# A change to a kernel

A Trainium2 kernel in raw Bass. Each change is traced through the code before it is run; then its result is given, and at the end why.

## The inputs

From the reference program:

~~~python
D_MODEL = 2048
BATCH = 1
SEQ = 512
DEPTH = 1
GRID_W = 64
ROPE_THETA = 10000.0
Q_BLOCK = 128
RMS_EPS = 1e-6
MLA_HEADS = 8
MLA_Q_RANK = 512
MLA_KV_RANK = 256
MLA_NOPE_DIM = 128
MLA_ROPE_DIM = 64
MLA_V_DIM = 128
GQA_HEADS = 8
GQA_KV_HEADS = 2
GQA_HEAD_DIM = 128
GQA_GROUP = GQA_HEADS // GQA_KV_HEADS
N_EXPERTS = 16
EC_CAPACITY = 2
EXPERT_FF = 1024
IN_WIDTHS = (
    MLA_Q_RANK,
    MLA_KV_RANK,
    MLA_ROPE_DIM,
    GQA_HEADS * GQA_HEAD_DIM,
    GQA_KV_HEADS * GQA_HEAD_DIM,
    GQA_KV_HEADS * GQA_HEAD_DIM,
    D_MODEL,
    D_MODEL,
)
IN_COLS = sum(IN_WIDTHS)
IN_SPLITS = tuple(int(s) for s in np.cumsum(IN_WIDTHS)[:-1])
kernel_name = "hybrid_mla_gqa_axial_ec_moe_encoder"
_drawn_inputs = setup_inputs
def setup_inputs(seed: int = 0) -> dict:
    key = jax.random.key(seed)
    ks = jax.random.split(key, 24)
    f32 = jnp.float32
    L = DEPTH
    def w(k, shape, fan_in):
        return jax.random.normal(k, shape, f32) * (fan_in ** -0.5)
    def gain(k, shape):
        return 1.0 + 0.02 * jax.random.normal(k, shape, f32)
    return {
        "x": jax.random.normal(ks[0], (BATCH, SEQ, D_MODEL), f32),
        "c": jax.random.normal(ks[1], (BATCH, D_MODEL), f32),
        "w_ada": w(ks[2], (L, D_MODEL, 6 * D_MODEL), D_MODEL),
        "b_ada": 0.02 * jax.random.normal(ks[3], (L, 6 * D_MODEL), f32),
        "g_mix": gain(ks[4], (L, D_MODEL)),
        "w_in": w(ks[5], (L, D_MODEL, IN_COLS), D_MODEL),
        "g_cq": gain(ks[6], (L, MLA_Q_RANK)),
        "g_ckv": gain(ks[7], (L, MLA_KV_RANK)),
        "w_uq": w(ks[8], (L, MLA_Q_RANK, MLA_HEADS * (MLA_NOPE_DIM + MLA_ROPE_DIM)), MLA_Q_RANK),
        "w_ukv": w(ks[9], (L, MLA_KV_RANK, MLA_HEADS * (MLA_NOPE_DIM + MLA_V_DIM)), MLA_KV_RANK),
        "g_qn": gain(ks[10], (L, GQA_HEAD_DIM)),
        "g_kn": gain(ks[11], (L, GQA_HEAD_DIM)),
        "w_br_a": w(ks[12], (L, MLA_HEADS * MLA_V_DIM, D_MODEL), MLA_HEADS * MLA_V_DIM),
        "w_br_b": w(ks[13], (L, GQA_HEADS * GQA_HEAD_DIM, D_MODEL), GQA_HEADS * GQA_HEAD_DIM),
        "w_out": w(ks[14], (L, D_MODEL, D_MODEL), D_MODEL),
        "g_ffn": gain(ks[15], (L, D_MODEL)),
        "w_router": w(ks[16], (L, D_MODEL, N_EXPERTS), D_MODEL),
        "w_e_gate": w(ks[17], (L, N_EXPERTS, D_MODEL, EXPERT_FF), D_MODEL),
        "w_e_up": w(ks[18], (L, N_EXPERTS, D_MODEL, EXPERT_FF), D_MODEL),
        "w_e_down": w(ks[19], (L, N_EXPERTS, EXPERT_FF, D_MODEL), EXPERT_FF),
        "g_final": gain(ks[20], (D_MODEL,)),
    }
def setup_inputs(seed=0):
    import zlib
    import numpy as np
    out = dict(_drawn_inputs(seed))
    spreads = {}
    factors = {'g_mix': 6.085,
     'g_cq': 8.0,
     'g_ckv': 8.0,
     'g_qn': 8.0,
     'g_kn': 7.905,
     'g_ffn': 2.917,
     'g_final': 2.875}
    for name, (base, spread) in spreads.items():
        noise = np.random.default_rng([zlib.crc32(name.encode()), seed]).standard_normal(out[name].shape)
        drawn = base * np.exp(spread * noise) if base else spread * noise
        out[name] = __import__('jax').numpy.asarray(drawn.astype(out[name].dtype))
    for name, factor in factors.items():
        out[name] = (out[name] * factor).astype(out[name].dtype)
    return out
~~~

## The kernel

This version passes the check below. Parts that the changes do not touch are left out, as marked.

~~~python
import math
from contextlib import ExitStack
import numpy as np
import concourse.bass as bass
from concourse import mybir
P = 128
D = 2048
S = 512
T = S // P
KD = D // P
QR, KVR, ROPE, DH = 512, 256, 64, 128
HM, HG, KVG = 8, 8, 2
# ... lines 13 to 16 left out
W = 512
EPS = 1e-6
# ... lines 19 to 21 left out
ADA_W, NADA = 1024, 4
ADA_BLOCKS = 6 * D // ADA_W
ADA_FIRST = 4
AHEAD = 5
ADA_AT = [(0, 1), (2, 3, 4), (5, 6, 7), (8, 9), (10, 11), (12, 13), (14, 15), ()]
# ... lines 27 to 33 stand in the diff
N_EXP = N_OUT + 32
G_Z, G_GATE = 0, 20
# ... lines 36 to 40 left out
QUERY = [8, 9, 10, 11, 13, 14, 15, 16]
ROWS = 4
KG = KD // ROWS
DJ = ROWS // 2
STEPS = KD // 2
# ... lines 46 to 51 stand in the diff
    half = ROPE // 2
    freqs = (np.float32(10000.0) ** (-np.arange(half, dtype=np.float32) / np.float32(half))).astype(np.float32)
# ... lines 54 to 59 left out
    cc, sc = tables(t % 64)
# ... lines 61 to 73 left out
def encoder_block(nc, x, c, w_ada, b_ada, g_mix, w_in, g_cq, g_ckv, w_uq, w_ukv, g_qn, g_kn,
# ... lines 75 to 79 left out
    x_v = x[0].rearrange("(t p) d -> p t d", p=P)
    out_v = out[0].rearrange("(t p) d -> p t d", p=P)
    w_ada_v = w_ada[0].rearrange("(k p) n -> p k n", p=P)
# ... lines 83 to 95 left out
    with ctx:
        KB = 1024
# ... lines 98 to 106 left out
        def at(region, offset, name, shape, dt=F32):
            size = 4 * math.prod(shape[1:])
            assert offset + size <= sizes[region], (name, offset, size)
            return nc.alloc_sbuf_tensor_at(name, shape, dt, offset=base[region] + offset)
# ... lines 111 to 113 left out
        ada_tile = at("ada", 0, "ada_tile", [P, NADA, ADA_W])
        ada_acc = at("ada", 16 * KB, "ada_acc", [P, ADA_W])
        ada_cols = at("A", 70 * KB, "ada_cols", [P, ADA_W])
        sil32 = at("ada", 16 * KB, "sil32", [P, KD, 32])
        zeros = at("ada", 18 * KB, "zeros", [P, W])
        sh_tile = at("B", 13 * KB, "sh_tile", [P, 4, ADA_W])
        sh_tiles = [sh_tile[:, i, :] for i in range(4)] + [ada_tile[:, i, :] for i in range(NADA)]
        sh_acc = [at("B", (29 + 4 * i) * KB, f"sh_acc{i}", [P, ADA_W]) for i in range(2)]
        sc_rows = at("B", 0, "sc_rows", [P, W])
# ... lines 123 to 140 left out
        first_scale = at("A", 0, "first_scale", [P, 8, ADA_W])
# ... lines 142 to 167 left out
        res = [at("A", 8 * i * KB, f"res{i}", [P, D]) for i in (0, 1, 6, 7)]
        def in_ring(c):
            return c - sum(o < c for o in ONCE)
        def expert_slot(p, c):
            if not (isinstance(p, int) and p == 0):
                return (c + 8) % NSLOT
            return NSLOT + ONCE.index(c) if c in ONCE else in_ring(c) % NSLOT
        def expert_full(p, c):
# ... lines 176 to 182 stand in the diff
        def wide_full(p, m):
            n = wide_slot(m)
            count = 16 * USES * p + 16 * ((m + 4) // 6)
            return [(e_full[2 * n + i], count) for i in range(2 if n == 5 else 1)]
# ... lines 187 to 189 left out
        x_sb = at("B", 0, "x_sb", [P, T, D])
        zc = at("B", 0, "zc", [P, T, LAT])
# ... lines 192 to 233 left out
        def small(name, shape, dt=F32):
            o = small_at[0]
            small_at[0] += (4 * math.prod(shape[1:]) + 31) // 32 * 32
            return at("small", o, name, shape, dt)
        ident = small("ident", [P, P])
        iota = small("iota", [P, 64])
        qtab = small("qtab", [P, S])
# ... lines 241 to 247 stand in the diff
        rstd = small("rstd", [P, 16])
        unused = small("unused", [P, 1])
        ssq2 = small("ssq2", [P, T, 4])
        zssq = small("zssq", [P, 16, T])
        zr = small("zr", [P, 16, T])
        eps_c = small("eps_c", [P, 1])
        nmax = small("nmax", [P, 2, 8])
        rsum = small("rsum", [P, 2, 8])
        aff = small("aff", [P, T, 2 * NE])
        fold4 = small("fold4", [P, NE])
        slots = small("slots", [P, T, NE + 2])
# ... lines 259 to 265 stand in the diff
        def sem(name):
            return ctx.enter_context(nc.semaphore(name))
# ... lines 268 to 274 stand in the diff
        ada_done, ada_col_done, ada_col_ready = sem("ada_done"), sem("ada_col_done"), sem("ada_col_ready")
        act_seq, dve_seq = sem("act_seq"), sem("dve_seq")
        a1_ready = sem("a1_ready")
        std_ready, rstd_ready, xn_ready = sem("std_ready"), sem("rstd_ready"), sem("xn_ready")
        xT_done, xT_act, xT_dve = sem("xT_done"), sem("xT_act"), sem("xT_dve")
        h32_ready, hT_hi_ready, hT_lo_ready = sem("h32_ready"), sem("hT_hi_ready"), sem("hT_lo_ready")
        sh_full = [sem(f"sh_full{i}") for i in range(4)]
        sc_used, sc_rows_ready, sc_col_done, sh_done = sem("sc_used"), sem("sc_rows_ready"), sem("sc_col_done"), sem("sh_done")
# ... lines 283 to 305 left out
        once_full = [sem(f"once_full{i}") for i in range(len(ONCE))]
# ... lines 307 to 312 left out
        scat_done, scat_added = sem("scat_done"), sem("scat_added")
# ... lines 314 to 332 stand in the diff
            if i in (KEYS0, KEYS1):
# ... lines 334 to 346 left out
        def _(sp):
            def load_chunk(n, c, src):
                sp.wait_ge(lo_ready, n + 1)
                width = src.shape[2]
                sp.dma_start(stage[:, c % NSTAGE, :, 0:width], src).then_inc(stage_full[c % NSTAGE], 16)
# ... lines 352 to 385 stand in the diff
                    i, full, _ = shift_slot(m)
                    sp.dma_start(sh_tiles[i], w_ada_v[:, m % KD, ADA_W * (m // KD):ADA_W * (m // KD + 1)]).then_inc(full, 16)
            def load_latent(n):
                c8, col, width = n // 2, QR * (n % 2), (QR, KVW)[n % 2]
                load_chunk(N_Z + n, n, w_in_v[:, 2 * c8:2 * c8 + 2, col:col + width])
# ... lines 391 to 418 stand in the diff
                load_gqa(24 + c8)
                half, u = c8 // 4, c8 % 4
                if c8 < NCOR:
                    sp.wait_ge(hT_lo_ready, 2 * KD)
# ... lines 423 to 443 left out
            def load_tables():
                sp.wait_ge(cor_added, 8)
                for dst, a, b in ((rope_kc, C_KC, C_KS), (rope_ks, C_KS, C_GC)):
                    sp.dma_start(dst[:, :, :], consts[:, a:b].rearrange("p (t f) -> p t f", t=T)).then_inc(tab_in, 16)
                for dst, a, b in ((rope_gc, C_GC, C_GS), (rope_gs, C_GS, C_GS + 256)):
                    sp.dma_start(dst[:, :, :, :], consts[:, a:b].rearrange("p (t h f) -> p t h f", t=T, h=2)).then_inc(tab_in, 16)
# ... lines 450 to 474 left out
            sp.wait_ge(ada_done, NADA + KD * (ADA_BLOCKS - ADA_FIRST))
# ... lines 476 to 497 left out
            sp.dma_start(w_rt[:, :, :].rearrange("p (k j) n -> p k j n", j=ROWS), w_router_v).then_inc(wr_in, 16)
            sp.dma_start(tri[:, :], consts[:, C_TRI:C_END]).then_inc(wr_in, 16)
            for t in range(T):
                sp.wait_ge(m_lo, min(KD, 4 * t + 7))
                sp.dma_start(x1[:, t, :], x_v[:, t, :]).then_inc(x1_in, 16)
# ... lines 503 to 505 left out
            def load_first_chunk(c):
                stage_of, step, e = c // (2 * STEPS), c % (2 * STEPS) // 2, c % 2
                src = (w_gate_v, w_up_v, w_down_v)[stage_of][step // 2][:, e:e + 1, step % 2 * 4 * W:(step % 2 + 1) * 4 * W]
                slot = e_slot[expert_slot(0, c)]
                sp.dma_start(slot[:, :, :].rearrange("p j n -> p (j n)").unsqueeze(1), src).then_inc(expert_full(0, c)[0], 16)
            def load_wide_chunk(p, m):
                stage_of, g, e = m // (2 * KG), m % (2 * KG) // 2, m % 2
                src = (w_gate_v, w_up_v, w_down_v)[stage_of][g][:, ds(2 * p + e, 1), :]
                n = wide_slot(m)
                if n < 5:
                    sp.dma_start(e_wide[n][:, :].unsqueeze(1), src).then_inc(e_full[2 * n], 16)
                else:
                    for i in range(2):
                        slot = e_slot[2 * n + i][:, :, :].rearrange("p j n -> p (j n)").unsqueeze(1)
                        sp.dma_start(slot, src[:, :, i * 4 * W:(i + 1) * 4 * W]).then_inc(e_full[2 * n + i], 16)
            def load_last_chunk(c):
# ... lines 522 to 524 left out
                if step < STEPS // 2:
                    rows = slice(step % 2 * 2, step % 2 * 2 + 2)
                    dst, src = slot[:, :, :], w_down_last_v[step // 2, expert, :, rows, 0:2 * W]
                else:
                    jd, u = 2 + (step - STEPS // 2) // 2, step % 2
                    dst = slot[:, :, :].rearrange("p j (i n) -> p (j i) n", n=W)
                    src = w_down_last_v[u, expert, :, :, jd * W:(jd + 1) * W]
                sp.dma_start(dst, src).then_inc(last_full(c)[0], 16)
# ... lines 533 to 572 left out
        @block.tensor
# ... lines 574 to 585 stand in the diff
                for i in range(8):
                    at_col = (8 // ROWS * (i % ROWS) + i // ROWS if by_rows else i) * P
                    piece = (ada_cols if by_rows else ada_acc)[:, at_col:at_col + P]
                    last = mm(bank[7][:, i:i + 1], piece, ones[:, 0:1], start=True, stop=True)
# ... lines 590 to 592 left out
            def later_columns(r, by_rows=False):
                ada_columns(r - 2, ada_done, KD * (r - ADA_FIRST + 1) + NADA, by_rows=by_rows)
            def dense_block(n0, g0, chunks, k0, act_hi, act_lo, weights_stationary, ready=None, ready_from=0, before=None, free_from=None, end_at=None):
                for cc in range(chunks):
# ... lines 597 to 602 left out
                    for b in range(4):
# ... lines 604 to 606 left out
                        for i, (a, w) in enumerate(passes):
                            if b == 0 and i == 2:
                                pe.wait_ge(lo_ready, n0 + cc + 1 + NSTAGE)
                            for kk in range(2):
                                first = cc == 0 and i == 0 and kk == 0
                                end = cc == (end_at or chunks) - 1 and i == 2 and kk == 1
                                k = 2 * cc + kk + k0
                                if weights_stationary:
                                    last = mm(bank[b][:, :], w[:, s, kk, b * P:(b + 1) * P], a[:, k, :], start=first, stop=end)
                                else:
                                    last = mm(bank[b][:, :], a[:, k, b * P:(b + 1) * P], w[:, s, kk, :], start=first, stop=end)
                        if b == 3:
# ... lines 619 to 647 stand in the diff
                        parts = [(bank[4 + b][:, 0:KVW], 0, KVW)]
# ... lines 649 to 655 stand in the diff
                            end = cc == 7 and i == 2 and kk == 1 and not (second and b < 2)
                            for acc, w0, w1 in parts:
                                last = mm(acc, a[:, 2 * cc + kk, b * P:(b + 1) * P], w[:, s, kk, w0:w1], start=first, stop=end)
                    if b == 3:
                        last.then_inc(chunk_used, 1)
                    elif cc == 7:
                        last.then_inc(acc_done, 1)
            for t in range(T):
                pe.wait_ge(xn_ready, t + 1)
                for i in range(4):
                    if t:
                        pe.wait_ge((xT_act, xT_dve)[i // 2], 2 * (t - 1) + i % 2 + 1)
                    for kk in range(4):
# ... lines 669 to 697 stand in the diff
                    shift_columns(1)
# ... lines 699 to 708 left out
            def correction_rows(cc):
                if cc == 0:
                    pe.wait_ge(cor_rows_ready, 2)
                    for half, b in ((0, 6), (1, 4)):
                        mm(bank[b][:, 0:HALF], ones[:, :], cor_rows[:, half, :], start=True, stop=True).then_inc(cor_done, 1)
# ... lines 714 to 815 left out
            def times_v(a, kt):
# ... lines 817 to 823 left out
                mm(bank[4][:, :], v, pT[:, kt % 2, :], start=kt == 0, stop=kt == 3).then_inc(pv_done, 1)
# ... lines 825 to 1159 left out
            for t in range(T):
                pe.wait_ge(scat_added, 16 * (PAIRS - 1) + 8 + t + 1)
                mm(bank[4 + t][:, :], selT[:, t * P:(t + 1) * P].bitcast(F32), y32[3][:, :], start=True, stop=True).then_inc(scat_done, 1)
        @block.scalar
        def _(act):
            A = nc.scalar.activation
            def hi(n, c, width=W):
                act.wait_ge(stage_full[c % NSTAGE], 2 * (n - c % NSTAGE) + 16)
                act.wait_ge(chunk_used, n + 1)
                A(w_hi[:, c % NSPLIT, :, 0:width], stage[:, c % NSTAGE, :, 0:width], ACT.Copy).then_inc(hi_ready, 1)
# ... lines 1170 to 1177 stand in the diff
                    act.wait_ge(xT_done, 4 * t + i + 1)
                    A(xT[:, 4 * i:4 * i + 4, t * P:(t + 1) * P], bank[i][:, :].rearrange("p (k q) -> p k q", k=4), ACT.Copy).then_inc(xT_act, 1)
            for t in range(T):
                act.wait_ge(x_in[t], 16)
                if t:
                    act.wait_ge(act_seq, t)
                A(junk[:, :], x_sb[:, t, :], ACT.Square, accum_out=ssq[:, t:t + 1]).then_inc(act_seq, 1)
                act.wait_ge(act_seq, t + 1)
                A(rstd[:, t:t + 1], ssq[:, t:t + 1], ACT.Sqrt, bias=eps_c[:, :], scale=1.0 / D).then_inc(std_ready, 1)
# ... lines 1187 to 1198 stand in the diff
                act.wait_ge(hT_lo_ready, k + 1)
                A(xT[:, k, :], xT[:, k, :], ACT.Identity, scale=a1[:, k:k + 1], bias=modcol[:, k:k + 1]).then_inc(h32_ready, 1)
                act.wait_ge(h32_ready, k + 1)
                act.wait_ge(chunk_used, N_Z + k // 2 * 2 + 2 + NSPLIT)
# ... lines 1203 to 1216 stand in the diff
                wait_bank(act, 0, b, N_Z + 15)
                A(zc[:, b, 0:QR], bank[b][:, :], ACT.Copy).then_inc(acc_free, 1)
# ... lines 1219 to 1227 left out
            def latent_squares(col, size, stat, first):
                for t in range(T):
                    act.wait_ge(act_seq, first + t)
                    A(zjunk[:, 0:size], zc[:, t, col:col + size], ACT.Square, accum_out=zssq[:, stat, t:t + 1]).then_inc(act_seq, 1)
# ... lines 1232 to 1260 left out
            def item_hi(i):
                dst, _, gain = transposition(i)
                act.wait_ge(pro_done, i + 1)
                src = bank[5 if i > QUERY[0] else 4 + i % 2][:, :]
                if gain is None:
                    A(dst, src, ACT.Copy).then_inc(pro_hi, 1)
                else:
                    A(dst, src, ACT.Copy, scale=gain).then_inc(pro_hi, 1)
# ... lines 1269 to 1282 left out
            def gate_block(j, first, last_block=False):
                for cc in range(2, 8):
# ... lines 1285 to 1294 left out
                    if first and cc == 6:
# ... lines 1296 to 1298 left out
                        A(zr[:, 13, :], zssq[:, 13, :], ACT.Sqrt, bias=eps_c[:, :], scale=1.0 / KVR).then_inc(zstd_ready, 1)
                for b in range(4):
                    wait_bank(act, G_GATE // 4 + j, b, N_GATE + 8 + 8 * j)
                    act.wait_ge(sig_out[b], 16 * j + 16)
                    A(sig[:, b, :], bank[b][:, :], ACT.Sigmoid).then_inc(acc_free, 1)
# ... lines 1304 to 1420 left out
            A(rstd[:, 8:12], ssq[:, 4:8], ACT.Sqrt, bias=eps_c[:, :], scale=1.0 / D).then_inc(std2_ready, 1)
# ... lines 1422 to 1462 left out
            def final_std(t):
                act.wait_ge(std3_ready, t + 1)
                A(ssq[:, 12 + t:13 + t], ssq[:, 8 + t:9 + t], ACT.Sqrt, bias=eps_c[:, :], scale=1.0 / D).then_inc(rstd3_ready, 1)
            def act_pair(p, first, last_pair):
# ... lines 1467 to 1473 left out
                for j in range(2):
                    A(sg[:, j, :], bank[j][:, :], ACT.Sigmoid).then_inc(sgm_ready, 1)
# ... lines 1476 to 1504 left out
        def _(dve):
            V = nc.vector
            seq = [0]
            def link(ins):
                seq[0] += 1
                ins.then_inc(dve_seq, 1)
                dve.wait_ge(dve_seq, seq[0])
            def lo(n, c, width=W):
                dve.wait_ge(hi_ready, n + 1)
                V.tensor_tensor(w_lo[:, c % NSPLIT, :, 0:width], stage[:, c % NSTAGE, :, 0:width],
                                w_hi[:, c % NSPLIT, :, 0:width].bitcast(F32), ALU.subtract).then_inc(lo_ready, 1)
            dve.sem_inc(lo_ready, NSTAGE)
            dve.sem_inc(ada_done, NADA)
# ... lines 1518 to 1521 left out
            V.memset(ones[:, :], 1.0)
            V.memset(sil32[:, :, :], 0.0)
# ... lines 1524 to 1541 stand in the diff
                    V.tensor_copy(xT[:, 4 * i:4 * i + 4, t * P:(t + 1) * P], bank[i][:, :].rearrange("p (k q) -> p k q", k=4)).then_inc(xT_dve, 1)
            for t in range(T):
                dve.wait_ge(std_ready, t + 1)
                V.reciprocal(rstd[:, 4 + t:5 + t], rstd[:, t:t + 1]).then_inc(rstd_ready, 1)
                dve.wait_ge(rstd_ready, t + 1)
# ... lines 1547 to 1552 stand in the diff
                    m = shift_count[0]
                    shift_count[0] += 1
                    half, k = m // KD, m % KD
                    i, full, count = shift_slot(m)
                    dve.wait_ge(full, count)
                    if k == 0:
                        V.tensor_scalar(sh_acc[half][:, :], sh_tiles[i], siluc[:, 0:1], None, ALU.mult).then_inc(sh_done, 1)
                    else:
                        dve.wait_ge(sh_done, m)
                        V.scalar_tensor_tensor(sh_acc[half][:, :], sh_tiles[i], siluc[:, k:k + 1], sh_acc[half][:, :],
                                               ALU.mult, ALU.add).then_inc(sh_done, 1)
            shift_count = [0]
            def ada_step(k, r, by_rows=False):
                m = KD * (r - ADA_FIRST) + k
                dve.wait_ge(ada_full[k % NADA], 16 * (SC_USES + 4 * (r - ADA_FIRST) + k // NADA + 1))
                if k == 0:
                    dve.wait_ge(ada_col_done, r - 1)
                    V.tensor_scalar(ada_acc[:, :], ada_tile[:, 0, :], siluc[:, 0:1], None, ALU.mult).then_inc(ada_done, 1)
                else:
                    dve.wait_ge(ada_done, m + NADA)
                    out_acc, tile, acc = ada_acc[:, :], ada_tile[:, k % NADA, :], ada_acc[:, :]
                    if by_rows and k == KD - 1:
                        out_acc = ada_cols[:, :].rearrange("q (j m) -> q m j", j=ROWS)
                        tile, acc = [a.rearrange("q (m j) -> q m j", j=ROWS) for a in (tile, acc)]
                    V.scalar_tensor_tensor(out_acc, tile, siluc[:, k:k + 1], acc, ALU.mult, ALU.add).then_inc(ada_done, 1)
# ... lines 1578 to 1595 stand in the diff
                for k in range(first, end):
                    dve.wait_ge(hT_hi_ready, KD + k + 1)
                    V.tensor_tensor(hT_lo[:, k, :], xT[:, k, :], hT_hi[:, k, :].bitcast(F32), ALU.subtract).then_inc(hT_lo_ready, 1)
# ... lines 1599 to 1624 stand in the diff
            lo(N_Z + 16, 0)
            lo(N_Z + 17, 1)
            shifted_lo(2, 4)
            shift_steps(4)
            lo(N_Z + 18, 2)
            shifted_lo(4, 6)
            shift_steps(5)
# ... lines 1632 to 1639 left out
            dve.wait_ge(hT_lo_ready, 2 * KD)
            V.memset(sh32[:, :, :], 0.0).then_inc(sh32_ready, 1)
            dve.wait_ge(sh32_ready, 1)
            V.tensor_copy(sh32[:, :, 0:1], modcol[:, 0:KD].unsqueeze(2)).then_inc(sh32_ready, 1)
# ... lines 1644 to 1648 left out
            def add_correction(half):
                dve.wait_ge(cor_done, half + 1)
                for t in range(T):
                    part = zc[:, t, HALF * half:HALF * (half + 1)]
                    V.tensor_tensor(part, part, bank[(6, 4)[half]][:, 0:HALF], ALU.add).then_inc(cor_added, 1)
# ... lines 1654 to 1704 left out
            def item_lo(i):
                _, dst, gain = transposition(i)
                hi_part = transposition(i)[0].bitcast(F32)
                src = bank[5 if i > QUERY[0] else 4 + i % 2][:, :]
                dve.wait_ge(pro_hi, i + 1)
                if gain is None:
                    V.tensor_tensor(dst, src, hi_part, ALU.subtract).then_inc(pro_ready, 1)
                else:
                    V.scalar_tensor_tensor(dst, src, gain, hi_part, ALU.mult, ALU.subtract).then_inc(pro_ready, 1)
# ... lines 1714 to 1931 left out
            src = affT[:, :]
            for i in range(CAP // 8):
                link(V.max(top[:, 8 * i:8 * i + 8], src))
                if i < CAP // 8 - 1:
                    link(V.match_replace(work[:, i % 2, :], top[:, 8 * i:8 * i + 8], src, -1.0))
                    src = work[:, i % 2, :]
# ... lines 1938 to 2048 left out
        def _(pool):
# ... lines 2050 to 2076 left out
~~~

## The check

Each version is built for the chip and then run in the instruction-level simulator with its race detector on. The run must end, and the outputs must be finite and agree with the reference within bounds. A version can fail by a data race, a semaphore race, a deadlock, NaN or inf, wrong values, a read of memory that it has not written, or a refusal by the build. The simulator fills memory that was never written with NaN and refuses most reads of bytes that still belong to an earlier tile.

## Change 1, to the kernel above

~~~diff
--- before.py
+++ after.py
@@ -27,7 +27,7 @@
 KVW = KVR + ROPE
 HALF = (QR + KVW) // 2
 NCOR = 3
-SC_USES = 24 // NADA + 2
+SC_USES = 20 // NADA + 2
 N_Z, N_GATE = 0, 40
 N_BR = N_GATE + 64
 N_OUT = N_BR + 32
@@ -46,6 +46,7 @@
 EC, NSLOT = 6 * STEPS, 12
 USES = EC // NSLOT
 ONCE = (15, 45, 46, 47)
+SCALES = ((0, 2), (2, 2), (4, 4), (8, 4), (12, 4))
 C_ID, C_FOLD, C_IOTA, C_QTAB = 0, 128, 192, 256
 C_KC, C_KS, C_GC, C_GS, C_TRI, C_END = 768, 896, 1024, 1280, 1536, 1664
 def shape_constants():
@@ -176,7 +177,7 @@
             if not (isinstance(p, int) and p == 0):
                 return e_full[expert_slot(p, c)], 16 * USES * p + 16 * ((c + 8) // NSLOT)
             if c in ONCE:
-                return once_full[ONCE.index(c)], 16
+                return once_full[ONCE.index(c)], 32
             return e_full[expert_slot(p, c)], 16 * (in_ring(c) // NSLOT) + 16
         def wide_slot(m):
             return (m + 4) % 6
@@ -241,7 +242,7 @@
         ones = small("ones", [P, P])
         modcol = small("modcol", [P, 96])
         bcol = small("bcol", [P, 96])
-        pcol = small("pcol", [P, 54])
+        pcol = small("pcol", [P, 38])
         siluc = small("siluc", [P, 16])
         a1 = small("a1", [P, KD])
         ssq = small("ssq", [P, 16])
@@ -259,7 +260,8 @@
         lmx = small("lmx", [P, 8])
         val = small("val", [P, 1])
         limit = small("limit", [32, 2])
-        prow = at("B", 32 * KB, "prow", [54, P])
+        prow = at("B", 32 * KB, "prow", [38, P])
+        crow = at("B", 36 * KB, "crow", [16, P])
         brow = at("B", 32 * KB + 512, "brow", [96, P])
         ffn_rows = at("B", 33 * KB, "ffn_rows", [3 * KG, P, ROWS])
         bank = [ctx.enter_context(nc.psum_tensor(f"bank{i}", [P, W], F32)) for i in range(8)]
@@ -268,7 +270,7 @@
         stage_full = [sem(f"stage_full{i}") for i in range(NSTAGE)]
         hi_ready, lo_ready, chunk_used = sem("hi_ready"), sem("lo_ready"), sem("chunk_used")
         acc_done, acc_free = sem("acc_done"), sem("acc_free")
-        consts_in, rows_in = sem("consts_in"), sem("rows_in")
+        consts_in, rows_in, c_in = sem("consts_in"), sem("rows_in"), sem("c_in")
         x_in = [sem(f"x_in{t}") for t in range(T)]
         cols_done, cols_ready, sigc_ready, siluc_ready = sem("cols_done"), sem("cols_ready"), sem("sigc_ready"), sem("siluc_ready")
         ada_full = [sem(f"ada_full{i}") for i in range(NADA)]
@@ -314,19 +316,23 @@
         std3_ready, rstd3_ready, res_ready = sem("std3_ready"), sem("rstd3_ready"), sem("res_ready")
         stored = sem("stored")
         def scale_slot(m):
+            if m < 4:
+                return first_scale[:, m, :], once_full[m], 16
             if m < 8:
-                return first_scale[:, m, :], sh_full[m // 2], 32
-            return ada_tile[:, m % NADA, :], ada_full[m % NADA], 16 * ((m - 8) // NADA) + 16
+                return first_scale[:, m, :], x_in[m - 4], 32
+            if 12 <= m < 16:
+                return first_scale[:, m - 8, :], x_in[m - 12], 48
+            return ada_tile[:, m % NADA, :], ada_full[m % NADA], 16 if m < 12 else 16 * ((m - 16) // NADA) + 32
         def shift_slot(m):
             if m < KD:
-                return m % 4, sh_full[m % 4], 16 * (m // 4) + 48
+                return m % 4, sh_full[m % 4], 16 * (m // 4) + 16
             turn, i = (m - KD) // 8, (m - KD) % 8
             if i < 4:
-                return i, sh_full[i], 16 * (KD // 4 + turn) + 48
-            return i, ada_full[i - 4], 16 * (SC_USES - 2 + turn) + 16
+                return 4 + i, ada_full[i], 16 * (SC_USES - 2 + turn) + 16
+            return i - 4, sh_full[i - 4], 16 * (KD // 4 + turn) + 16
         def transposition(i):
             if i < 6:
-                gain = pcol[:, 48 + i:49 + i]
+                gain = pcol[:, 32 + i:33 + i]
                 return (cqT_hi[:, i, :], cqT_lo[:, i, :], gain) if i < 4 else (ckvT_hi[:, i - 4, :], ckvT_lo[:, i - 4, :], gain)
             if i == 6:
                 return krT_hi[:, :], krT_lo[:, :], None
@@ -352,34 +358,37 @@
             def load_ada(m, k, r):
                 sp.wait_ge(ada_done, m + 1)
                 sp.dma_start(ada_tile[:, k % NADA, :], w_ada_v[:, k, ds(r * ADA_W, ADA_W)]).then_inc(ada_full[k % NADA], 16)
-            for row, n, src in ((32, 16, c[0]), (0, 16, g_mix[0]), (16, 16, g_ffn[0]), (48, 4, g_cq[0]), (52, 2, g_ckv[0])):
+            for t in range(T):
+                sp.dma_start(x_sb[:, t, :], x_v[:, t, :]).then_inc(x_in[t], 16)
+            for row, n, src in ((0, 16, g_mix[0]), (16, 16, g_ffn[0]), (32, 4, g_cq[0]), (36, 2, g_ckv[0])):
                 sp.dma_start(prow[row:row + n, :], src.rearrange("(k p) -> k p", p=P)).then_inc(rows_in, 16)
             sp.dma_start(brow[:, :], b_ada[0].rearrange("(k p) -> k p", p=P)).then_inc(rows_in, 16)
             sp.dma_start(ffn_rows[0:KG, :, :], g_ffn[0].rearrange("(k p j) -> k p j", p=P, j=ROWS)).then_inc(rows_in, 16)
             sp.dma_start(ffn_rows[KG:3 * KG, :, :], b_ada[0, 3 * D:5 * D].rearrange("(k p j) -> k p j", p=P, j=ROWS)).then_inc(rows_in, 16)
-            sp.dma_start(ident[:, :], consts[:, C_ID:C_FOLD]).then_inc(rows_in, 16)
-            for t in range(T):
-                sp.dma_start(x_sb[:, t, :], x_v[:, t, :]).then_inc(x_in[t], 16)
             sc_count, sh_count = [0], [0]
             def load_scale(n):
                 for _ in range(n):
                     m = sc_count[0]
                     sc_count[0] += 1
-                    if m >= 8 + NADA:
+                    if m >= 20:
                         sp.wait_ge(sc_used, m - NADA + 1)
-                    k, col = 2 * (m % 8), D + W * (m // 8)
+                    elif m >= 12:
+                        sp.wait_ge(sc_used, m - 8 + 1)
+                    elif 4 <= m < 8:
+                        sp.wait_ge(x_in[m - 4], 16)
+                    ks = 4 if m < 8 else 2
+                    k, col = (4 * (m % 4), D + W // 2 * (m // 4)) if m < 8 else (2 * (m % 8), D + W * (m // 8))
                     tile, full, _ = scale_slot(m)
-                    sp.dma_start(tile.rearrange("p (k n) -> p k n", k=2), w_ada_v[:, k:k + 2, col:col + W]).then_inc(full, 16)
+                    sp.dma_start(tile.rearrange("p (k n) -> p k n", k=ks), w_ada_v[:, k:k + ks, col:col + ADA_W // ks]).then_inc(full, 16)
             def load_shift(n):
                 for _ in range(n):
                     m = sh_count[0]
                     sh_count[0] += 1
                     if m == 0:
                         sp.wait_ge(xT_done, 16)
-                        sp.wait_ge(sc_used, 8)
-                    if m >= KD + 8:
+                    if m >= KD + 4:
                         sp.wait_ge(sh_done, m - 7)
-                    elif m >= KD + 4:
+                    elif m >= KD:
                         sp.wait_ge(sc_used, 32)
                     elif m >= 4:
                         sp.wait_ge(sh_done, m - 3)
@@ -391,28 +400,34 @@
             def load_gqa(n):
                 j, c8 = (n - 16) // 8, n % 8
                 load_chunk(N_Z + n, n, w_in_v[:, 2 * c8:2 * c8 + 2, LAT + W * j:LAT + W * (j + 1)])
-            load_scale(8)
+            load_scale(4)
             load_latent(0)
             load_latent(1)
+            load_scale(6)
+            load_latent(2)
+            load_scale(2)
+            load_latent(3)
+            load_scale(4)
+            load_latent(4)
+            load_latent(5)
             for dst, a, b in ((iota, C_IOTA, C_QTAB), (qtab, C_QTAB, C_KC)):
                 sp.dma_start(dst[:, :], consts[:, a:b]).then_inc(consts_in, 16)
-            for q in range(1, 4):
+            for n, shifts in ((6, (1, 3, 0, 1)), (10, (2, 2, 0, 2))):
+                load_scale(4)
+                load_latent(n)
+                load_shift(shifts[0])
                 load_scale(2)
-                load_latent(4 * q - 2)
-                load_shift(1)
+                load_latent(n + 1)
+                load_shift(shifts[1])
                 load_scale(2)
-                load_latent(4 * q - 1)
-                load_shift(1)
-                load_scale(4)
-                load_latent(4 * q)
-                load_shift(1)
-                load_latent(4 * q + 1)
-                load_shift(2)
+                load_latent(n + 2)
+                load_shift(shifts[2])
+                load_latent(n + 3)
+                load_shift(shifts[3])
             load_latent(14)
-            load_shift(2)
             load_latent(15)
-            load_shift(3)
-            for n, shifts in ((16, 3), (17, 3), (18, 3), (19, 3), (20, 0), (21, 0), (22, 0), (23, 0)):
+            load_shift(5)
+            for n, shifts in ((16, 4), (17, 4), (18, 4), (19, 4), (20, 0), (21, 0), (22, 0), (23, 0)):
                 load_gqa(n)
                 load_shift(shifts)
             for c8 in range(8):
@@ -574,12 +589,15 @@
         def _(pe):
             mm = nc.tensor.matmul
             pe.sem_inc(chunk_used, NSPLIT)
-            pe.wait_ge(rows_in, 16 * 9)
-            nc.tensor.transpose(bank[5][:, 0:54], prow[:, :], ident[0:54, 0:54])
-            nc.tensor.transpose(bank[5][:, 64:160], brow[:, :], ident[0:96, 0:96])
-            for j in range(ROWS):
-                last = nc.tensor.transpose(bank[5][:, 160 + 3 * KG * j:160 + 3 * KG * (j + 1)], ffn_rows[:, :, j], ident[0:3 * KG, 0:3 * KG])
-            last.then_inc(cols_done, 1)
+            pe.wait_ge(c_in, 32)
+            nc.tensor.transpose(bank[4][:, 0:16], crow[:, :], ident[0:16, 0:16]).then_inc(cols_done, 1)
+            def row_columns():
+                pe.wait_ge(rows_in, 16 * 7)
+                nc.tensor.transpose(bank[5][:, 0:38], prow[:, :], ident[0:38, 0:38])
+                nc.tensor.transpose(bank[5][:, 64:160], brow[:, :], ident[0:96, 0:96])
+                for j in range(ROWS):
+                    last = nc.tensor.transpose(bank[5][:, 160 + 3 * KG * j:160 + 3 * KG * (j + 1)], ffn_rows[:, :, j], ident[0:3 * KG, 0:3 * KG])
+                last.then_inc(cols_done, 1)
             def ada_columns(i, done, count, ada_acc=ada_acc, by_rows=False):
                 pe.wait_ge(done, count)
                 pe.wait_ge(ada_col_ready, i + 1)
@@ -619,29 +637,35 @@
                             last.then_inc(chunk_used, 1)
                         elif cc == (end_at or chunks) - 1:
                             last.then_inc(acc_done, 1)
+            def scale_half(h, u):
+                if h == 0 and u == 0:
+                    pe.wait_ge(siluc_ready, 2)
+                tile, full, count = scale_slot(4 * h + u)
+                pe.wait_ge(full, count)
+                for j in range(4):
+                    last = mm(bank[6 + h][32 * j:32 * j + 32, 0:W // 2], sil32[:, 4 * u + j, :], tile[:, j * (W // 2):(j + 1) * (W // 2)],
+                              start=u == 0, stop=u == 3)
+                last.then_inc(sc_used, 1)
             def scale_unit(q, u):
                 m = 8 * q + 2 * u
-                if u == 0:
-                    pe.wait_ge(siluc_ready, 2)
                 for j in range(4):
                     tile, full, count = scale_slot(m + j // 2)
                     if j % 2 == 0:
                         pe.wait_ge(full, count)
                     last = mm(bank[7][32 * j:32 * j + 32, :], sil32[:, 4 * u + j, :], tile[:, j % 2 * W:(j % 2 + 1) * W], start=u == 0, stop=u == 3)
                 last.then_inc(sc_used, 2)
-            def scale_columns(q):
-                pe.wait_ge(sc_rows_ready, q + 1)
-                for i in range(4):
-                    last = mm(bank[7][:, i:i + 1], sc_rows[:, i * P:(i + 1) * P], ones[:, 0:1], start=True, stop=True)
+            def scale_columns(r):
+                pe.wait_ge(sc_rows_ready, r + 1)
+                for i in range(SCALES[r][1]):
+                    last = mm(bank[7 if r else 6][:, i:i + 1], sc_rows[:, i * P:(i + 1) * P], ones[:, 0:1], start=True, stop=True)
                 last.then_inc(sc_col_done, 1)
             def latent_chunk(n, between):
                 cc, second = n // 2, n % 2
-                pe.wait_ge(hT_lo_ready, 2 * cc + 2)
+                pe.wait_ge(hT_hi_ready, 2 * cc + 2)
                 pe.wait_ge(hi_ready, N_Z + n + 1)
                 s = n % NSPLIT
                 for b in range(4):
-                    if b == 2:
-                        between()
+                    between(n, b)
                     if not second:
                         parts = [(bank[b][:, :], 0, W)]
                     elif b < 3:
@@ -649,7 +673,9 @@
                     else:
                         parts = [(bank[4][:, KVW:W], 0, W - KVW), (bank[5][:, KVW:2 * KVW + KVW - W], W - KVW, KVW)]
                     for i, (a, w) in enumerate([(hT_hi, w_hi), (hT_lo, w_hi), (hT_hi, w_lo)]):
-                        if b == 0 and i == 2:
+                        if b == 0 and i == 1:
+                            pe.wait_ge(hT_lo_ready, 2 * cc + 2)
+                        elif b == 0 and i == 2:
                             pe.wait_ge(lo_ready, N_Z + n + 1 + NSTAGE)
                         for kk in range(2):
                             first = cc == 0 and i == 0 and kk == 0 and not (second and b != 2)
@@ -669,29 +695,38 @@
                         k = 4 * i + kk
                         last = nc.tensor.transpose(bank[i][:, kk * P:(kk + 1) * P], x_sb[:, t, k * P:(k + 1) * P], ident[:, :])
                     last.then_inc(xT_done, 1)
-                if t == 0:
-                    pe.wait_ge(cols_ready, 4)
-                    for b in (4, 5):
-                        mm(bank[b][:, :], ident[:, :], zeros[:, :], start=True, stop=False)
+                    if t == 3 and i == 1:
+                        scale_half(0, 3)
+                if t == 1:
+                    row_columns()
                 if t == 2:
-                    scale_unit(0, 0)
-            for u in range(1, 4):
-                scale_unit(0, u)
+                    for u in range(3):
+                        scale_half(0, u)
             scale_columns(0)
-            for _ in range(2):
-                mm(bank[6][:, :], ident[:, :], zeros[:, :], start=True, stop=True)
+            pe.wait_ge(cols_ready, 4)
+            for b in (4, 5):
+                mm(bank[b][:, :], ident[:, :], zeros[:, :], start=True, stop=False)
+            def between(n, b):
+                q, u = n // 4, n % 4
+                if (n, b) == (1, 0):
+                    for v in range(4):
+                        scale_half(1, v)
+                elif (n, b) == (1, 2):
+                    scale_columns(1)
+                elif (n, b) in ((2, 0), (2, 2), (2, 3), (3, 0)):
+                    scale_unit(1, ((2, 0), (2, 2), (2, 3), (3, 0)).index((n, b)))
+                elif (n, b) == (3, 2):
+                    scale_columns(2)
+                elif q in (1, 2) and u < 3 and b == 2:
+                    for v in ((0,), (1,), (2, 3))[u]:
+                        scale_unit(q + 1, v)
             for n in range(16):
-                q, u = n // 4, n % 4
                 if n == 8:
                     pe.wait_ge(consts_in, 16 * 2)
-                if q < 3 and u == 3:
-                    scale_columns(q + 1)
-                if n == 14:
+                if n in (7, 11):
+                    scale_columns(n // 4 + 2)
+                if n == 15:
                     shift_columns(0)
-                def between():
-                    if q < 3:
-                        for v in ((0,), (1,), (2, 3), ())[u]:
-                            scale_unit(q + 1, v)
                 latent_chunk(n, between)
             def shift_ahead(cc):
                 if cc == 3:
@@ -1170,8 +1205,10 @@
             def load_table(function):
                 A(unused[:, :], ones[:, 0:1], function)
             act.sem_inc(acc_free, 4)
-            act.wait_ge(cols_ready, 2)
-            A(siluc[:, :], pcol[:, 32:48], ACT.Sigmoid).then_inc(sigc_ready, 1)
+            act.dma_start(ident[:, :], consts[:, C_ID:C_FOLD]).then_inc(c_in, 16)
+            act.dma_start(crow[:, :], c[0].rearrange("(k p) -> k p", p=P)).then_inc(c_in, 16)
+            act.wait_ge(cols_done, 1)
+            A(siluc[:, :], bank[4][:, 0:16], ACT.Sigmoid).then_inc(sigc_ready, 1)
             load_table(ACT.Sqrt)
             def transposed_x(t):
                 for i in range(2):
@@ -1187,12 +1224,12 @@
                 if t:
                     transposed_x(t - 1)
             transposed_x(T - 1)
-            def scaled_hi(q):
-                act.wait_ge(a1_ready, q + 1)
-                if q == 0:
+            def scaled_hi(r):
+                act.wait_ge(a1_ready, r + 1)
+                if r == 0:
                     act.wait_ge(xT_act, 8)
                     act.wait_ge(xT_dve, 8)
-                for k in range(4 * q, 4 * q + 4):
+                for k in range(SCALES[r][0], sum(SCALES[r])):
                     A(hT_hi[:, k, :], xT[:, k, :], ACT.Copy, scale=a1[:, k:k + 1]).then_inc(hT_hi_ready, 1)
             def shifted_hi(k):
                 act.wait_ge(ada_col_ready, 2 + k // 8)
@@ -1203,14 +1240,12 @@
                 A(hT_hi[:, k, :], xT[:, k, :], ACT.Copy).then_inc(hT_hi_ready, 1)
             def latent_hi(n):
                 hi(N_Z + n, n, (QR, KVW)[n % 2])
-            latent_hi(0)
-            latent_hi(1)
-            for q in range(4):
-                scaled_hi(q)
-                if q:
-                    latent_hi(4 * q + 1)
-                for n in range(4 * q + 2, min(4 * q + 5, 16)):
+            for r, (first, end) in enumerate(((0, 1), (1, 3), (3, 5), (5, 9), (9, 13))):
+                for n in range(first, end):
                     latent_hi(n)
+                scaled_hi(r)
+            for n in range(13, 16):
+                latent_hi(n)
             shifted_hi(0)
             shifted_hi(1)
             for b in range(4):
@@ -1524,18 +1559,19 @@
             V.memset(zeros[:, :], 0.0)
             V.memset(aff[:, :, NE:2 * NE], 0.0)
             V.memset(eps_c[:, :], EPS)
-            dve.wait_ge(cols_done, 1)
-            V.tensor_copy(pcol[:, :], bank[5][:, 0:54]).then_inc(cols_ready, 1)
-            V.tensor_copy(bcol[:, :], bank[5][:, 64:160]).then_inc(cols_ready, 1)
-            dve.wait_ge(cols_ready, 2)
-            ffn_cols = bank[5][:, 160:160 + 3 * KD].rearrange("p (j s k) -> p s k j", j=ROWS, s=3)
-            V.tensor_copy(pcol[:, 16:32].rearrange("p (k j) -> p k j", j=ROWS), ffn_cols[:, 0, :, :]).then_inc(cols_ready, 1)
-            V.tensor_copy(bcol[:, 48:80].rearrange("p (s k j) -> p s k j", s=2, j=ROWS), ffn_cols[:, 1:3, :, :]).then_inc(cols_ready, 1)
-            dve.wait_ge(cols_ready, 4)
             dve.wait_ge(sigc_ready, 1)
-            V.tensor_tensor(siluc[:, :], siluc[:, :], pcol[:, 32:48], ALU.mult).then_inc(siluc_ready, 1)
+            V.tensor_tensor(siluc[:, :], siluc[:, :], bank[4][:, 0:16], ALU.mult).then_inc(siluc_ready, 1)
             dve.wait_ge(siluc_ready, 1)
             V.tensor_copy(sil32[:, :, 0:1], siluc[:, :].unsqueeze(2)).then_inc(siluc_ready, 1)
+            def columns():
+                dve.wait_ge(cols_done, 2)
+                V.tensor_copy(pcol[:, :], bank[5][:, 0:38]).then_inc(cols_ready, 1)
+                V.tensor_copy(bcol[:, :], bank[5][:, 64:160]).then_inc(cols_ready, 1)
+                dve.wait_ge(cols_ready, 2)
+                ffn_cols = bank[5][:, 160:160 + 3 * KD].rearrange("p (j s k) -> p s k j", j=ROWS, s=3)
+                V.tensor_copy(pcol[:, 16:32].rearrange("p (k j) -> p k j", j=ROWS), ffn_cols[:, 0, :, :]).then_inc(cols_ready, 1)
+                V.tensor_copy(bcol[:, 48:80].rearrange("p (s k j) -> p s k j", s=2, j=ROWS), ffn_cols[:, 1:3, :, :]).then_inc(cols_ready, 1)
+                dve.wait_ge(cols_ready, 4)
             def transposed_x(t):
                 for i in range(2, 4):
                     dve.wait_ge(xT_done, 4 * t + i + 1)
@@ -1547,6 +1583,8 @@
                 V.tensor_scalar(x_sb[:, t, :], x_sb[:, t, :], rstd[:, 4 + t:5 + t], None, ALU.mult).then_inc(xn_ready, 1)
                 if t:
                     transposed_x(t - 1)
+                if t == 2:
+                    columns()
             transposed_x(T - 1)
             def shift_steps(n):
                 for _ in range(n):
@@ -1578,18 +1616,20 @@
             def ada_finish(i, r):
                 dve.wait_ge(ada_col_done, i + 2)
                 V.tensor_tensor(modcol[:, ds(8 * r, 8)], bank[7][:, 0:8], bcol[:, ds(8 * r, 8)], ALU.add).then_inc(ada_col_ready, 1)
-            def scale_rows(q):
-                dve.wait_ge(sc_used, 8 * q + 8)
-                V.tensor_copy(sc_rows[:, :], bank[7][:, :]).then_inc(sc_rows_ready, 1)
-            def scale_quarter(q):
-                dve.wait_ge(sc_col_done, q + 1)
-                k = 4 * q
-                link(V.scalar_tensor_tensor(modcol[:, 16 + k:20 + k], bank[7][:, 0:4], 1.0, bcol[:, 16 + k:20 + k], ALU.add, ALU.add))
-                V.tensor_tensor(a1[:, k:k + 4], modcol[:, 16 + k:20 + k], pcol[:, k:k + 4], ALU.mult).then_inc(a1_ready, 1)
-            def scaled_lo(q):
-                for k in range(4 * q, 4 * q + 4):
+            def scale_rows(r):
+                dve.wait_ge(sc_used, 2 * sum(SCALES[r]))
+                width = P * SCALES[r][1]
+                V.tensor_copy(sc_rows[:, 0:width], bank[7 if r else 6][:, 0:width]).then_inc(sc_rows_ready, 1)
+            def scale_part(r):
+                dve.wait_ge(sc_col_done, r + 1)
+                k, n = SCALES[r]
+                link(V.scalar_tensor_tensor(modcol[:, 16 + k:16 + k + n], bank[7 if r else 6][:, 0:n], 1.0, bcol[:, 16 + k:16 + k + n],
+                                            ALU.add, ALU.add))
+                V.tensor_tensor(a1[:, k:k + n], modcol[:, 16 + k:16 + k + n], pcol[:, k:k + n], ALU.mult).then_inc(a1_ready, 1)
+            def scaled_lo(r):
+                for k in range(SCALES[r][0], sum(SCALES[r])):
                     dve.wait_ge(hT_hi_ready, k + 1)
-                    dve.wait_ge(a1_ready, q + 1)
+                    dve.wait_ge(a1_ready, r + 1)
                     V.scalar_tensor_tensor(hT_lo[:, k, :], xT[:, k, :], a1[:, k:k + 1], hT_hi[:, k, :].bitcast(F32),
                                            ALU.mult, ALU.subtract).then_inc(hT_lo_ready, 1)
             def shifted_lo(first, end):
@@ -1599,26 +1639,32 @@
             def latent_lo(n):
                 lo(N_Z + n, n, (QR, KVW)[n % 2])
             scale_rows(0)
+            scale_part(0)
+            scaled_lo(0)
             latent_lo(0)
-            scale_quarter(0)
             latent_lo(1)
-            scaled_lo(0)
-            for q in range(3):
-                shift_steps(1)
-                latent_lo(4 * q + 2)
-                shift_steps(1)
-                latent_lo(4 * q + 3)
-                shift_steps(1)
-                scale_rows(q + 1)
-                latent_lo(4 * q + 4)
-                scale_quarter(q + 1)
-                scaled_lo(q + 1)
-                shift_steps(2)
-                latent_lo(4 * q + 5)
+            scale_rows(1)
+            scale_part(1)
+            scaled_lo(1)
+            latent_lo(2)
+            latent_lo(3)
+            for r, n, steps in ((2, 4, (0, 0, 1, 2)), (3, 8, (0, 3, 2, 1))):
+                scale_rows(r)
+                latent_lo(n)
+                scale_part(r)
+                scaled_lo(r)
+                shift_steps(steps[0])
+                for i in range(1, 4):
+                    latent_lo(n + i)
+                    shift_steps(steps[i])
+            scale_rows(4)
+            latent_lo(12)
+            scale_part(4)
+            scaled_lo(4)
             shift_steps(2)
-            latent_lo(14)
-            shift_steps(3)
-            latent_lo(15)
+            for n in range(13, 16):
+                latent_lo(n)
+                shift_steps(3)
             ada_finish(0, 0)
             shifted_lo(0, 2)
             shift_steps(3)
~~~

### Trace

1. The diff, in order.
- `SC_USES` becomes 7; `SCALES` is added.
- `once_full` expects 32.
- `pcol`/`prow` shrink to 38; `crow` is new at B 36 KB; semaphore `c_in` is new.
- `scale_slot`, `shift_slot` and the gain columns are renumbered.
- SP: x is loaded first, `c` and `ident` leave SP, and the scale/shift/latent order is new.
- PE: a transpose of `crow` into bank 4, `row_columns` in bank 5, `scale_half` in banks 6 and 7, and `between(n, b)`.
- `latent_chunk` waits on hi, then lo.
- ACT: two DMAs, a wait on `cols_done` instead of `cols_ready`, new hi order.
- DVE: `columns()` moves later; scale and shift steps are reordered.

2. Do the tile semaphore counts agree? Scale m=0..3 puts 16 on `once_full[m]`, so the expert load later reaches 32, which matches. Scale m=4..7 puts `x_in` at 32 and SP first waits `x_in[m - 4]` for 16, so ACT's wait for 16 is met only by the x load. m=12..15 reaches 48 and follows `sc_used` >= m-7, that is, after PE consumed the tile at 32. `ada_full` serves m=8..11 and 16..31, five uses each; m=16 expects 16, m=31 expects 16*3+32=80. Shift m=16 expects 16*5+16=96, and m=24 expects 112, so seven uses in all, equal to `SC_USES`. `sh_full` gets four uses, then 80 at m=20 and 96 at m=28. These close.

3. Are shift slots reused too early? m=4 waits `sh_done` 1. m=16..19 reuse `ada_tile` and wait `sc_used` 32; the total is 8 halves of 1 plus 12 units of 2, which is 32. m=20 reuses slot 0 of m=12 and waits `sh_done` 13. m=24 reuses the slot of m=16 and waits 17. SP issues 5+6+5+16=32 loads. DVE's printed steps before chunk 15 ends use m in order. Closed.

4. Do the small rows overlap? `prow` is 32 to 32.5 KB, `brow` to 33, `ffn_rows` 33 to 35, `crow` 36 to 36.5. `sh_acc0` covers 29 to 33 and `sh_acc1` 33 to 37, but both are written by DVE after `columns()`, which waits `cols_done` 2, after all PE transposes of those rows. `rows_in` now has 4+1+2=7 DMAs, as `16 * 7` expects. `sc_rows` at B 0 overlays x_sb t=0, and DVE has waited for `xT_done` 16 before `scale_rows(0)`. Closed.

5. Do PSUM banks collide? Bank 4 holds the c columns: ACT reads after `cols_done` 1, DVE reads after `sigc_ready`, and the zeroing of banks 4 and 5 waits `cols_ready` 4, later on DVE. Bank 6 serves `scale_half(0, u)` and `scale_columns(0)` behind `sc_rows_ready`. Bank 7: `scale_half(1, v)` at n=1, columns at (1,2), then `scale_unit(1, 0)` at (2,0). The last comes after `hT_hi_ready` 4, which needs `scaled_hi(1)`, so `a1_ready` 2, so DVE's read of the two columns is over. At n=4 the wait is 6, which needs r=2; at n=8 it is 10, needing r=3. The order holds.

6. Can the new order lock up? PE n=1 needs `hT_hi_ready` 2 and w_hi of chunk 1; ACT does `latent_hi(0)`, `scaled_hi(0)`, `latent_hi(1)`. `scale_rows(1)` waits `sc_used` 8, i.e. 4+4, from n=1, after DVE's lo(0) and lo(1). `scale_rows(2)` waits 16, from m=8..15, whose loads need only `sc_used` 8. `scale_rows(4)` waits 32. No cycle is seen.

7. Which waits went with the removed ACT block? The old line `act.wait_ge(cols_ready, 2)` waited on a DVE increment that came after `V.memset(ones[:, :], 1.0)` and `V.memset(eps_c[:, :], EPS)` on DVE. The new line is `act.wait_ge(cols_done, 1)`. `cols_done` 1 comes from PE's transpose of `crow`, which waits only on `c_in` 32; `c_in` is raised only by ACT's own two DMAs. No DVE instruction is in that chain.

8. Does ACT read anything DVE memsets before its next DVE-derived wait? Immediately after the sigmoid, `load_table(ACT.Sqrt)` runs `A(unused[:, :], ones[:, 0:1], function)`, a read of `ones`. Then for t=0 the waits are `x_in[0]` 16 and `act_seq` 1; the Sqrt uses `bias=eps_c[:, :]`. `act_seq` is ACT's own count and `x_in` is a DMA count. Neither orders ACT behind DVE.

9. Could another line close it? The start of the ACT block is printed through `load_table`: only `act.sem_inc(acc_free, 4)` and the two DMAs stand before the wait. DVE waits on `sigc_ready` after the memsets, which orders DVE behind ACT's sigmoid, the opposite direction. ACT first meets a DVE-derived order in `transposed_x(0)`, since `xT_done` follows `xn_ready`; that call comes in the loop's trip t=1, after the first Sqrt reads of `eps_c`. The lines left out of DVE cannot add a wait to ACT. The Trainium skill's architecture page says the engines run in parallel and synchronize only through semaphores, so both reads are unordered with the writes.

10. Would stale bytes show first? The memsets are short and ACT waits for two DMAs, whose fixed cost the skill's DMA page puts near 2 µs, so the values are probably in place by then. That is timing, not ordering, so NaN is less likely than a reported race. `sil32` and `zeros` are read by PE behind `siluc_ready` 2 and `cols_ready` 4, both from later DVE work, and are ordered.

11. Weighing: counts, slots, banks and progress close. The lost DVE-to-ACT order on `ones` and `eps_c` exists on every schedule. The forecast is a data race, first on `ones` in `load_table(ACT.Sqrt)`.

Verdict before the run: it fails with a data race (chance of passing: 8 in 100).

### Result

The version failed with a data race.

~~~text
RaceCondition: Single-core race (core 0)
READ(ones_212) without proper synchronization with prior op WRITE(ones_212) which is DVE instruction #1, but this READ is only synchronized with DVE instructions through #0.
Prior Instruction I-9765 : DVE Memset out=[dt.float32@ones_212_set:[[128, 128], [1, 128]]] mode=Const constant=1065353216 
Current Instruction I-8122 : ACT Activation out=[dt.float32@unused_220_set:[[1, 128], [1, 1]]] in=[dt.float32@ones_212_set:[[128, 128], [1, 1]], 0, 1, 0] func=ActivationFunctionType.Sqrt 
~~~

## Trying a fix

Steps 7 to 9 found it: the message's READ is `load_table(ACT.Sqrt)`, its WRITE the `ones` memset, DVE #1; ACT is synchronized only through DVE #0. `eps_c` shares the slip. ACT must wait for later DVE work; `siluc_ready` 1 supplies it before both reads.

~~~diff
--- before.py
+++ after.py
@@ -1210,4 +1210,5 @@
             act.wait_ge(cols_done, 1)
             A(siluc[:, :], bank[4][:, 0:16], ACT.Sigmoid).then_inc(sigc_ready, 1)
+            act.wait_ge(siluc_ready, 1)
             load_table(ACT.Sqrt)
             def transposed_x(t):
~~~

DVE raises `siluc_ready` to 1 by the multiply that follows both memsets in its queue, so ACT's reads of `ones` and `eps_c` come after them. No lock-up arises: ACT raises `sigc_ready` before it waits. The second increment is ordered after the first by DVE's own wait, and no count changes. The main risk is another fault in the renumbered tiles or the left-out lines, hidden by this early stop. Chance of passing: 82 in 100.

The patched version passed the check.

The run confirms that the wait on `siluc_ready` 1 removes the reported race and that no other fault stops the check; the patched version was not run on a chip. The patch cures the fault and keeps the whole change. It gives up the overlap of `load_table(ACT.Sqrt)` with DVE's multiply, slightly more order than the two reads need; an increment on the `eps_c` memset, with the later counts raised, would also serve.

## Why change 1 failed

The rule is that two engines are ordered only through semaphores, as the Trainium skill's architecture page says: a constant written by DVE needs a chain from DVE to every ACT read of it. Before the change, `act.wait_ge(cols_ready, 2)` gave that chain, because DVE raised `cols_ready` by copies issued after its memsets.

On a chip (not run) the hazard is real but its harm is unclear: the reported read feeds only `unused` in the printed lines, whereas the unordered `eps_c` feeds `rstd`. ACT's DMA waits make a late memset unlikely, but order nothing.

The trace in hindsight. The forecast was right, and by the true cause: step 7 decided it by following the removed `cols_ready` wait, and step 8 named both exposed reads.

Step 2 is false in "m=16 expects 16": `16 * ((m - 16) // NADA) + 32` gives 32, and 16 belongs to m=8..11. Its end value of 80 and the five uses stand, so the closure holds.

The pass shows no fault that the checker finds in the counts, banks and progress closed by steps 2 to 6.

To carry over. When a wait is removed or moved to another semaphore, list everything that the waiting engine then reads and another engine wrote, constants and table-load dummies included, and check that a chain of waits still leads from each write to its read. A chain through the writing engine serves only where it leaves that engine after the write.
